# A change to a kernel

A Trainium2 kernel in raw Bass. Each change is traced through the code before it is run; then its result is given, and at the end why.

## The inputs

From the reference program:

~~~python
D_MODEL = 1024
BATCH = 1
SEQ = 2048
DEPTH = 1
PLE_DIM = 256
HEAD_DIM = 64
ATTN_HEADS = 8
KV_HEADS = 2
ATTN_WIDTH = ATTN_HEADS * HEAD_DIM
IDX_HEADS = 4
IDX_DIM = 64
TOPK_MAX = 256
Q_BLOCK = 128
POOL_WINDOWS = (2, 4, 8, 16)
POOL_GROUPS = len(POOL_WINDOWS)
POOL_WIDTH = D_MODEL - ATTN_WIDTH
POOL_GROUP_DIM = POOL_WIDTH // POOL_GROUPS
MIX_WIDTH = ATTN_WIDTH + POOL_WIDTH
D_FF = 4 * D_MODEL
ROPE_THETA = 500000.0
ROT_DIM = HEAD_DIM // 4
EPS = 1e-6
ATTN_SCALE = HEAD_DIM ** -0.5
IDX_SCALE = IDX_DIM ** -0.5
IN_WIDTHS = (ATTN_HEADS * HEAD_DIM,
             KV_HEADS * HEAD_DIM,
             KV_HEADS * HEAD_DIM,
             IDX_HEADS * IDX_DIM,
             IDX_DIM,
             IDX_HEADS,
             POOL_WIDTH)
IN_WIDTH = sum(IN_WIDTHS)
IN_SPLITS = tuple(int(v) for v in np.cumsum(IN_WIDTHS)[:-1])
kernel_name = "hybrid_dsa_pool_parallel_block"
_drawn_inputs = setup_inputs
def setup_inputs(seed: int = 0) -> dict:
    key = jax.random.key(seed)
    ks = jax.random.split(key, 20)
    f32 = jnp.float32
    def nrm(k, shape, fan_in):
        return jax.random.normal(k, shape, f32) * (fan_in ** -0.5)
    def gain(k, n):
        return 1.0 + 0.05 * jax.random.normal(k, (DEPTH, n), f32)
    x = jax.random.normal(ks[0], (BATCH, SEQ, D_MODEL), f32)
    p = jax.random.normal(ks[1], (DEPTH, BATCH, SEQ, PLE_DIM), f32)
    offset = jax.random.randint(ks[2], (BATCH, 1), 0, 4096, dtype=jnp.int32)
    positions = (offset + jnp.arange(SEQ, dtype=jnp.int32)[None, :]).astype(jnp.int32)
    return {
        "x": x,
        "p": p,
        "positions": positions,
        "g_mix_pre": gain(ks[3], D_MODEL),
        "w_in": nrm(ks[4], (DEPTH, D_MODEL, IN_WIDTH), D_MODEL),
        "w_pool": nrm(ks[5], (DEPTH, POOL_GROUPS, POOL_GROUP_DIM, POOL_GROUP_DIM), POOL_GROUP_DIM),
        "pool_scale": 1.0 + 0.1 * jax.random.normal(ks[6], (DEPTH, POOL_WIDTH), f32),
        "w_o": nrm(ks[7], (DEPTH, MIX_WIDTH, D_MODEL), MIX_WIDTH),
        "g_mix_post": gain(ks[8], D_MODEL),
        "g_mlp_pre": gain(ks[9], D_MODEL),
        "w_up": nrm(ks[10], (DEPTH, D_MODEL, D_FF), D_MODEL),
        "w_down": nrm(ks[11], (DEPTH, D_FF, D_MODEL), D_FF),
        "g_mlp_post": gain(ks[12], D_MODEL),
        "w_ple_gate": nrm(ks[13], (DEPTH, D_MODEL, D_MODEL), D_MODEL),
        "w_ple_proj": nrm(ks[14], (DEPTH, PLE_DIM, D_MODEL), PLE_DIM),
        "g_ple_post": gain(ks[15], D_MODEL),
    }
def setup_inputs(seed=0):
    import zlib
    import numpy as np
    out = dict(_drawn_inputs(seed))
    spreads = {}
    factors = {}
    for name, (base, spread) in spreads.items():
        noise = np.random.default_rng([zlib.crc32(name.encode()), seed]).standard_normal(out[name].shape)
        drawn = base * np.exp(spread * noise) if base else spread * noise
        out[name] = __import__('jax').numpy.asarray(drawn.astype(out[name].dtype))
    for name, factor in factors.items():
        out[name] = (out[name] * factor).astype(out[name].dtype)
    return out
~~~

## The kernel

This version passes the check below. Parts that the changes do not touch are left out, as marked.

~~~python
from contextlib import ExitStack
import numpy as np
import concourse.bass as bass
from concourse import mybir
P = 128
F32 = mybir.dt.float32
F32R = mybir.dt.float32r
I32 = mybir.dt.int32
ALU = mybir.AluOpType
ACT = mybir.ActivationFunctionType
AX_X = mybir.AxisListType.X
HEAD = 64
Q_HEADS = 8
KV_HEADS = 2
IDX_HEADS = 4
KEEP = 256
WINDOWS = (2, 4, 8, 16)
HALO = 16
ROT_HALF = 8
THETA = 500000.0
EPS = 1e-6
MASKED = -1.0e30
TAKEN = -3.0e38
ROUND = 12582912.0
TWO_PI = (6.28125, 1.9340515136718750e-3, 2 * np.pi - 6.28125 - 1.9340515136718750e-3)
PI_SAFE = 3.1415925
TILES = 16
STEPS = [(0, 1, P, 2 * P)] + [(i, 2, P * (i + 2), P * (i + 3)) for i in range(1, TILES - 1, 2)] + [(TILES - 1, 1, TILES * P, 0)]
def blocks_of(keys):
    tiles = keys // P
    n = -(-tiles // 4)
    cuts = [tiles * b // n * P for b in range(n + 1)]
    return [(lo, hi - lo) for lo, hi in zip(cuts, cuts[1:])]
class Count:
    def __init__(self, per_group):
        self.per = per_group
        self.before = [sum(per_group[g] * STEPS[g][1] for g in range(n)) for n in range(len(STEPS))]
    def at(self, g, t, k):
        return self.before[g] + t * self.per[g] + k
def hybrid_block(nc, x, p, positions, g_mix_pre, w_in, w_pool, pool_scale, w_o, g_mix_post,
                 g_mlp_pre, w_up, w_down, g_mlp_post, w_ple_gate, w_ple_proj, g_ple_post, out):
    S, D = x.shape[1], x.shape[2]
    T = S // P
    K = D // P
    W_IN = w_in.shape[2]
    FF = w_up.shape[2]
    PLE = p.shape[3]
    KP = PLE // P
    G = len(WINDOWS)
    Z_A, Z_B = 512, 1024
    Z_POOL = W_IN - G * P
    Z_C = Z_POOL - Z_B
    CH = 512
    CT = CH // P
    NCH = S // CH
    FT = FF // P
    QUARTERS = 4
    QF = FT // QUARTERS
    PIECES = 2 * FT
    AHEAD = 3
    ZB = Q_HEADS + IDX_HEADS + 2 * (KV_HEADS + 1)
    NQ = Q_HEADS + IDX_HEADS
    assert (S, D, T, K, FT) == (2048, 1024, 16, 8, 32) and Z_C == HEAD + IDX_HEADS
    h2_dram = nc.dram_tensor("h2_scratch", [S, D], F32, kind="Internal").ap()
    hnT_dram = nc.dram_tensor("hnT_scratch", [P, K, S], F32, kind="Internal").ap()
    q_dram = nc.dram_tensor("q_scratch", [S, NQ * HEAD], F32, kind="Internal").ap()
    pool_dram = nc.dram_tensor("pool_scratch", [P, G, S], F32, kind="Internal").ap()
    with ExitStack() as ctx:
        def alloc(stack):
            return lambda name, shape, dt=F32: stack.enter_context(nc.sbuf_tensor(name, shape, dt))
        def sem(name):
            return ctx.enter_context(nc.semaphore(name))
        bank = ctx.enter_context(nc.psum_tensor("bank", [P, 8, 512], F32))
# ... lines 74 to 112 left out
        sbB = alloc(tile_stack)
        wo_sb = sbB("wo_sb", [P, K, D])
        score = sbB("score", [P, S])
        work = sbB("work", [P, S])
        probs = sbB("probs", [P, 2, S])
        relu = sbB("relu", [P, 2, 512])
        probsT = sbB("probsT", [P, 2, 512])
        mask = sbB("mask", [P, S])
        q_t = sbB("q_t", [P, NQ, 2, HEAD])
        q_parts = sbB("q_parts", [P, NQ, P], F32R)
        mixT_t = sbB("mixT_t", [P, K, P])
        o_sb = sbB("o_sb", [P, Q_HEADS, HEAD])
        x_t = sbB("x_t", [P, D])
        h2_t = sbB("h2_t", [P, D])
        hn2_t = sbB("hn2_t", [P, D])
        hn2T_t = sbB("hn2T_t", [P, K, P])
        g_post_row = sbB("g_post_row", [P, D])
        top8 = sbB("top8", [P, 8])
        block_max = sbB("block_max", [P, 2, 4])
        neg_max = sbB("neg_max", [P, Q_HEADS])
        denom = sbB("denom", [P, Q_HEADS])
        inv_denom = sbB("inv_denom", [P, Q_HEADS])
        ssB = sbB("ssB", [P, 4])
        msB = sbB("msB", [P, 2])
# ... lines 137 to 190 left out
        mixer_step = sem("mixer_step")
# ... lines 192 to 201 left out
        qi_hi = sem("qi_hi")
        qi_lo = sem("qi_lo")
        tail_ld = sem("tail_ld")
        idx_ps = sem("idx_ps")
        relu_rdy = sem("relu_rdy")
        score_step = sem("score_step")
        top_step = sem("top_step")
        mask_rdy = sem("mask_rdy")
        s_ps = sem("s_ps")
        masked_s = sem("masked_s")
        negmax_rdy = sem("negmax_rdy")
        exp_rdy = sem("exp_rdy")
        pT_ps = sem("pT_ps")
# ... lines 215 to 256 left out
        out_st = sem("out_st")
        x_tiles = x[0].rearrange("(t p) d -> t p d", p=P)
        out_tiles = out[0].rearrange("(t p) d -> t p d", p=P)
        top_blocks = [len(blocks_of(g[3])) if g[3] > KEEP else 0 for g in STEPS]
        idx_n = Count([IDX_HEADS * n for n in top_blocks])
        score_n = Count([IDX_HEADS * n + 1 if n else 0 for n in top_blocks])
        top_n = Count([2 * KEEP // 8 + 1 if n else 0 for n in top_blocks])
        head_n = Count([Q_HEADS * len(blocks_of(g[2])) for g in STEPS])
        UP = ((0, 1), (4, 5))
        DOWN = (((4, 5, 6, 7), (0, 1, 2, 3)), ((0, 1, 2, 3), (4, 5, 6, 7)))
        HN = 4
        KS = K // HN
        def split4(ap):
            return ap.rearrange("p (a b) -> p a b", b=P)
        def piece_width(p):
            return P if p % (2 * QF) < QF else 512
        def raw_piece(p):
            load = w_raw[:, p // 2 % 2, :]
            if piece_width(p) == P:
                return load.rearrange("p (k f) -> p k f", f=2 * P)[:, :, (p % 2) * P:(p % 2 + 1) * P]
            return load.rearrange("p (a d) -> p a d", d=512)[:, (p % 2) * 2:(p % 2) * 2 + 2, :]
        def over(cols, width):
            return cols.unsqueeze(2).to_broadcast([P, cols.shape[1], width])
        def twice(ap):
            heads = ap.rearrange("p (a d) -> p a d", d=HEAD)
            return heads.unsqueeze(2).to_broadcast([P, heads.shape[1], 2, HEAD])
        block = ctx.enter_context(nc.Block())
        @block.sync
        def _(sp):
            def row_over_partitions(dst, src):
                return sp.dma_start(dst, src.to_broadcast([P, D]))
            sp.dma_start(pos_i[:], positions[0].rearrange("(t p) -> p t", p=P),
# ... lines 289 to 293 left out
            def load_x(i, u):
                sp.dma_start(x_in[:, u, :], x_tiles[i]).then_inc(x_ld[u], 16)
            def hold():
                sp.nop(nofuse=True)
# ... lines 298 to 410 left out
        def _(pool):
            pool.memset(ident[:], 0.0).then_inc(setup_step, 1)
            pool.memset(causal[:], 0.0).then_inc(setup_step, 1)
            pool.memset(zp[:, :, 0:HALO], 0.0).then_inc(setup_step, 1)
            pool.memset(minus_half[:], -0.5).then_inc(setup_step, 1)
            for n in range(ROT_HALF):
                f = np.float32(THETA) ** np.float32(-2.0 * n / (2 * ROT_HALF))
                pool.memset(freq[:, n:n + 1], float(f)).then_inc(setup_step, 1)
            for g, w in enumerate(WINDOWS):
                pool.memset(edge[:, g, :], 1.0).then_inc(setup_step, 1)
            pool.wait_ge(setup_step, 4 + ROT_HALF + G)
            for g, w in enumerate(WINDOWS):
                for t in range(w - 1):
                    pool.memset(edge[:, g, t:t + 1], float(w) / (t + 1)).then_inc(const_rdy, 1)
            pool.affine_select(out=ident[:], in_=ident[:], compare_op=ALU.not_equal, fill=1.0, base=0,
                               pattern=[[-1, P]], channel_multiplier=1).then_inc(const_rdy, 1)
            pool.affine_select(out=causal[:], in_=causal[:], compare_op=ALU.is_ge, fill=MASKED, base=P,
                               pattern=[[-1, 384]], channel_multiplier=1).then_inc(const_rdy, 1)
            pool.wait_ge(const_rdy, sum(WINDOWS) - G + 2)
            def inv_root(i, u):
                pool.wait_ge(ms_rdy, i + 1)
                nc.gpsimd.tensor_tensor(rstd[:, u:u + 1], ms[:, u:u + 1], minus_half[:], ALU.pow).then_inc(rstd_rdy, 1)
            STEPS = 10
            def mixer(i, first):
                pool.wait_ge(zp_ev, i + 1)
                if not first:
                    pool.wait_ge(y_ps, i)
                W = HALO + P
                done = [0]
                def link(ins):
                    done[0] += 1
                    ins.then_inc(mixer_step, 1)
                    pool.wait_ge(mixer_step, i * STEPS + done[0])
                sums = [sum_a, sum_b, sum_a, sum_b]
                src = zp
                for g in range(G):
                    lo, sh = 2 ** (g + 1) - 1, 2 ** g
                    link(nc.gpsimd.tensor_tensor(sums[g][:, g:G, lo:W], src[:, g:G, lo:W],
                                                 src[:, g:G, lo - sh:W - sh], ALU.add))
                    src = sums[g]
                if first:
                    for g in range(G):
                        edged = sums[g][:, g, HALO:2 * HALO]
                        nc.gpsimd.tensor_tensor(edged, edged, edge[:, g, :], ALU.mult).then_inc(edge_step, 1)
                    pool.wait_ge(edge_step, G)
                for g, w in enumerate(WINDOWS):
                    pool.nop(nofuse=True)
                    link(nc.gpsimd.tensor_scalar(r_pool[:, g, :], sums[g][:, g, HALO:W], 1.0 / w, None, ALU.mult))
                link(nc.gpsimd.tensor_tensor(r_pool[:], r_pool[:], zp[:, :, HALO:W], ALU.subtract))
                pool.nop(nofuse=True)
                link(nc.gpsimd.tensor_copy(zp[:, :, 0:HALO], zp[:, :, P:P + HALO]))
# ... lines 462 to 472 left out
            mixer(T - 1, False)
            def tail_roots(i):
                for n in range(2):
                    pool.wait_ge(msB_rdy, 2 * i + n + 1)
                    nc.gpsimd.tensor_tensor(rstdB[:, n:n + 1], msB[:, n:n + 1], minus_half[:],
                                            ALU.pow).then_inc(rstdB_rdy, 1)
            with pool.Fori(0, T) as i:
                tail_roots(i)
            with pool.Fori(0, NCH) as c:
                for n in range(2 * CT):
                    pool.wait_ge(msC_rdy, 2 * CT * c + n + 1)
                    nc.gpsimd.tensor_tensor(rstdC[:, n:n + 1], msC[:, n:n + 1], minus_half[:],
                                            ALU.pow).then_inc(rstdC_rdy, 1)
        @block.scalar
        def _(act):
            act.wait_ge(turns_rdy, 1)
            nc.scalar.activation(trig[:], turns[:], ACT.Sin).then_inc(trig_rdy, 1)
            def evacuate_z(i, u, stored):
# ... lines 491 to 494 left out
                nc.scalar.activation(zb[:, 0:8, :], bank[:, 2, :].rearrange("p (a d) -> p a d", d=HEAD),
                                     ACT.Copy, scale=HEAD ** -0.5).then_inc(za_ev, 1)
                act.wait_ge(zb_ps, i + 1)
                nc.scalar.copy(zb[:, 12:16, :].rearrange("p (a e) d -> p a e d", e=2), twice(bank[:, 3, 0:128])).then_inc(zb_ev, 1)
# ... lines 499 to 504 left out
            def evacuate_pool(i, first):
                act.wait_ge(zp_ps, i + 1)
                if not first:
                    act.wait_ge(mixer_step, 10 * i)
                nc.scalar.copy(zp[:, :, HALO:], split4(bank[:, 5, :])).then_inc(zp_ev, 1)
            def evacuate_k(i):
                act.wait_ge(kT_ps, i + 1)
                nc.scalar.copy(k_hi[:, :, bass.ts(i, P)], split4(bank[:, 6, 0:3 * P])).then_inc(k_hi_ev, 1)
# ... lines 513 to 534 left out
            def split_queries(i, indexer):
                if indexer:
                    act.wait_ge(qiT_ps, i)
                    nc.scalar.copy(q_parts[:, Q_HEADS:, :], split4(bank[:, 2, :])).then_inc(qi_hi, 1)
                act.wait_ge(qT_ps, i + 1)
                for n in range(2):
                    nc.scalar.copy(q_parts[:, 4 * n:4 * n + 4, :], split4(bank[:, 5 + n, :])).then_inc(q_hi, 1)
            def idx_relu(g, t):
                n = 0
                for o, w in blocks_of(STEPS[g][3]):
                    for h in range(IDX_HEADS):
                        act.wait_ge(idx_ps, idx_n.at(g, t, n + 1))
                        if n >= 2:
                            act.wait_ge(score_step, score_n.at(g, t, n - 1))
                        nc.scalar.activation(relu[:, n % 2, 0:w], bank[:, n % 2, 0:w], ACT.Relu).then_inc(relu_rdy, 1)
                        n += 1
            def tail(i):
                act.wait_ge(oT_ps, i + 1)
                nc.scalar.copy(mixT_t[:, 0:4, :], split4(bank[:, 5, :])).then_inc(mixT_rdy, 1)
                for n in range(2):
                    act.wait_ge(wo_ps, i + 1)
                    nc.scalar.activation(hn2_t[:, n * 512:(n + 1) * 512], bank[:, n, :], ACT.Square,
                                         scale=float(D) ** -0.5, accum_out=ssB[:, n:n + 1]).then_inc(ssB_rdy, 1)
                act.wait_ge(h2_step, 3 * i + 3)
                nc.scalar.activation(hn2_t[:], h2_t[:], ACT.Square, scale=float(D) ** -0.5,
                                     accum_out=ssB[:, 2:3]).then_inc(ssB_rdy, 1)
            def attend(g, t, i):
                keys = STEPS[g][2]
                blks = blocks_of(keys)
                nb = len(blks)
                def exp(h):
                    act.wait_ge(negmax_rdy, Q_HEADS * i + h + 1)
                    nc.scalar.activation(probs[:, h % 2, 0:keys], probs[:, h % 2, 0:keys], ACT.Exp,
                                         bias=neg_max[:, h:h + 1], accum_out=denom[:, h:h + 1]).then_inc(exp_rdy, 1)
                exp(0)
                for h in range(Q_HEADS):
                    if h + 1 < Q_HEADS:
                        exp(h + 1)
                    for b, (o, w) in enumerate(blks):
                        m = h * nb + b
                        act.wait_ge(pT_ps, head_n.at(g, t, m + 1))
                        if m >= 2:
                            act.wait_ge(pv_ps, head_n.at(g, t, m - 1))
                        nc.scalar.copy(probsT[:, m % 2, 0:w], bank[:, 5 + m % 2, 0:w]).then_inc(pT_ev, 1)
            def attn_step(g, t, i):
                split_queries(i, top_blocks[g] > 0)
                if top_blocks[g]:
                    idx_relu(g, t)
                if g > 0:
                    tail(i - 1)
                attend(g, t, i)
            for g, (i0, n, _, _) in enumerate(STEPS):
                if g < 2 or n == 1:
                    for t in range(n):
                        attn_step(g, t, i0 + t)
                else:
                    with act.Fori(0, n) as t:
                        attn_step(g, t, i0 + t)
            tail(T - 1)
            def mlp_chunk(c, first):
                def split(p):
                    if p >= PIECES:
                        return
                    act.wait_ge(raw_ld[p // 2 % 2], 16 * (PIECES // 4 * c + p // 4 + 1))
                    if p >= 4 or not first:
                        act.wait_ge(piece_used, PIECES * c + p - 3)
                    nc.scalar.copy(w_hi[:, p % 4, :].rearrange("p (k f) -> p k f", f=piece_width(p)), raw_piece(p)).then_inc(w_hi_rdy, 1)
                split(0)
                act.wait_ge(hn2T_ld, 16 * c + 16)
                for n in range(HN):
                    ks = slice(KS * n, KS * (n + 1))
                    nc.scalar.copy(hn_hi[:, ks, :], hn_lo[:, ks, :].bitcast(F32)).then_inc(hn_hi_rdy, 1)
                for p in range(1, AHEAD):
                    split(p)
                for n in range(2):
                    act.wait_ge(pT2_ps, 2 * c + n + 1)
                    nc.scalar.copy(pT[:, n, :], bank[:, (3, 7)[n], :]).then_inc(pT2_ev, 1)
                for q in range(QUARTERS):
                    for f in range(QF):
                        split(2 * QF * q + f + AHEAD)
                        F = QF * q + f
                        act.wait_ge(piece_used, PIECES * c + 2 * QF * q + f + 1)
                        if F >= 2 or not first:
                            act.wait_ge(hid_step, 2 * (FT * c + F - 1))
                        nc.scalar.activation(square[:, f % 2, :], bank[:, UP[q % 2][f % 2], :], ACT.Relu).then_inc(relu2_step, 1)
                        act.wait_ge(relu2_step, 2 * (FT * c + F) + 1)
                        nc.scalar.activation(square[:, f % 2, :], square[:, f % 2, :], ACT.Square).then_inc(relu2_step, 1)
                    for d in range(QF):
                        split(2 * QF * q + QF + d + AHEAD)
                for a in range(CT):
                    act.wait_ge(down_ev, 2 * CT * QUARTERS * (c + 1) - CT + a + 1)
                    if a > 0:
                        act.wait_ge(ssC_rdy, 3 * CT * c + a)
                    nc.scalar.activation(junk[:], y[:, a, :], ACT.Square, scale=float(D) ** -0.5,
                                         accum_out=ssC[:, a:a + 1]).then_inc(ssC_rdy, 1)
                for a in range(CT):
                    i = CT * c + a
                    act.wait_ge(out_step, 2 * i)
                    for n in range(2):
                        act.wait_ge(gate_ps, 2 * i + n + 1)
                        nc.scalar.activation(sig[:, n * 512:(n + 1) * 512], bank[:, (2, 4)[n], :],
                                             ACT.Sigmoid).then_inc(sig_rdy, 1)
                    for n in range(2):
                        act.wait_ge(ge_rdy, 2 * i + n + 1)
                        nc.scalar.activation(junk[:, n * 512:(n + 1) * 512], sig[:, n * 512:(n + 1) * 512], ACT.Square,
                                             scale=float(D) ** -0.5, accum_out=ssC[:, CT + n:CT + n + 1]).then_inc(ssC_rdy, 1)
                    act.wait_ge(out_step, 2 * i + 2)
                    act.dma_start(out[0, bass.ts(i, P), :], out_t[:]).then_inc(out_st, 16)
# ... lines 643 to 646 left out
        def _(dve):
# ... lines 648 to 650 left out
            def link(ins):
                done[0] += 1
                ins.then_inc(rot_setup, 1)
                dve.wait_ge(rot_setup, done[0])
# ... lines 655 to 669 left out
            def norm(i, u):
                dve.wait_ge(ss_rdy, i + 1)
                nc.vector.tensor_scalar(ms[:, u:u + 1], ss[:, u:u + 1], EPS, None, ALU.add).then_inc(ms_rdy, 1)
                dve.wait_ge(rstd_rdy, i + 1)
                nc.vector.tensor_scalar(xn[:], x_in[:, u, :], rstd[:, u:u + 1], None, ALU.mult).then_inc(xn_rdy, 1)
# ... lines 675 to 684 left out
            def evacuate_y(i):
                dve.wait_ge(y_ps, i + 1)
                dve.wait_ge(pool_st, 16 * i)
                nc.vector.tensor_tensor(y_pool[:], split4(bank[:, 0, :]), over(pool_scale_col[:], P), ALU.mult).then_inc(y_ev, 1)
# ... lines 689 to 719 left out
            def weigh_scores(g, t, i):
                keys = STEPS[g][3]
                n = 0
                for o, w in blocks_of(keys):
                    for h in range(IDX_HEADS):
                        dve.wait_ge(relu_rdy, idx_n.at(g, t, n + 1))
                        dst, wh = score[:, o:o + w], w_idx[:, i, h:h + 1]
                        if h == 0:
                            nc.vector.tensor_scalar(dst, relu[:, n % 2, 0:w], wh, None, ALU.mult).then_inc(score_step, 1)
                        else:
                            dve.wait_ge(score_step, score_n.at(g, t, n))
                            nc.vector.scalar_tensor_tensor(out=dst, in0=relu[:, n % 2, 0:w], scalar=wh, in1=dst,
                                                           op0=ALU.mult, op1=ALU.add).then_inc(score_step, 1)
                        n += 1
                dve.wait_ge(score_step, score_n.at(g, t, n))
                last = score[:, keys - 2 * P:keys]
                nc.vector.tensor_tensor(last, last, causal[:, bass.ds(P - P * t, 2 * P)], ALU.add).then_inc(score_step, 1)
                dve.wait_ge(score_step, score_n.at(g, t, n + 1))
            def take_top(g, t, rounds):
                keys = STEPS[g][3]
                for r in rounds:
                    src = score if r == 0 else work
                    dve.nop(nofuse=True)
                    nc.vector.max(top8[:], src[:, 0:keys]).then_inc(top_step, 1)
                    dve.wait_ge(top_step, top_n.at(g, t, 2 * r + 1))
                    dve.nop(nofuse=True)
                    nc.vector.match_replace(work[:, 0:keys], top8[:], src[:, 0:keys], TAKEN).then_inc(top_step, 1)
                    dve.wait_ge(top_step, top_n.at(g, t, 2 * r + 2))
            def mask_rest(g, t):
                keys = STEPS[g][3]
                nc.vector.tensor_tensor(work[:, 0:keys], work[:, 0:keys], score[:, 0:keys], ALU.is_equal).then_inc(top_step, 1)
                dve.wait_ge(top_step, top_n.at(g, t, KEEP // 4 + 1))
                nc.vector.tensor_scalar(mask[:, 0:keys], work[:, 0:keys], MASKED, None, ALU.mult).then_inc(mask_rdy, 1)
            def residual(i):
                dve.wait_ge(ssB_rdy, 3 * i + 2)
                nc.vector.tensor_scalar(msB[:, 0:1], ssB[:, 0:1], ssB[:, 1:2], EPS, ALU.add, ALU.add).then_inc(msB_rdy, 1)
                dve.wait_ge(rstdB_rdy, 2 * i + 1)
                dve.wait_ge(h2_st, 16 * i)
                for n in range(2):
                    cols = slice(n * 512, (n + 1) * 512)
                    nc.vector.scalar_tensor_tensor(out=h2_t[:, cols], in0=bank[:, n, :], scalar=rstdB[:, 0:1],
                                                   in1=g_post_row[:, cols], op0=ALU.mult, op1=ALU.mult).then_inc(h2_step, 1)
                dve.wait_ge(h2_step, 3 * i + 2)
                dve.wait_ge(tail_ld, 32 * i + 32)
                nc.vector.tensor_tensor(h2_t[:], h2_t[:], x_t[:], ALU.add).then_inc(h2_step, 1)
            def normalise(i):
                dve.wait_ge(ssB_rdy, 3 * i + 3)
                nc.vector.tensor_scalar(msB[:, 1:2], ssB[:, 2:3], EPS, None, ALU.add).then_inc(msB_rdy, 1)
                dve.wait_ge(rstdB_rdy, 2 * i + 2)
                nc.vector.tensor_scalar(hn2_t[:], h2_t[:], rstdB[:, 1:2], None, ALU.mult).then_inc(hn2_rdy, 1)
            def evacuate_hn2T(i):
                dve.wait_ge(hn2T_ps, i + 1)
                dve.wait_ge(hn2T_st, 16 * i)
                for n in range(2):
                    nc.vector.tensor_tensor(hn2T_t[:, 4 * n:4 * n + 4, :], split4(bank[:, 5 + n, :]),
                                            over(g_mlp_col[:, 4 * n:4 * n + 4], P), ALU.mult).then_inc(hn2T_rdy, 1)
            def mask_head(g, t, i, h):
                blks = blocks_of(STEPS[g][2])
                nb = len(blks)
                dve.wait_ge(pT_ps, head_n.at(g, t, max(h - 1, 0) * nb))
                for b, (o, w) in enumerate(blks):
                    m = h * nb + b
                    dve.wait_ge(s_ps, head_n.at(g, t, m + 1))
                    dve.nop(nofuse=True)
                    nc.vector.tensor_tensor_reduce(out=probs[:, h % 2, o:o + w], in0=bank[:, 2 + m % 3, 0:w],
                                                   in1=mask[:, o:o + w], scale=1.0, scalar=TAKEN, op0=ALU.add,
                                                   op1=ALU.max, accum_out=block_max[:, h % 2, b:b + 1]).then_inc(masked_s, 1)
                dve.wait_ge(masked_s, head_n.at(g, t, (h + 1) * nb))
                nc.vector.tensor_reduce(neg_max[:, h:h + 1], block_max[:, h % 2, 0:nb], AX_X, ALU.max,
                                        negate=True).then_inc(negmax_rdy, 1)
            def outputs(g, t, i):
                dve.wait_ge(pv_ps, head_n.at(g, t, head_n.per[g]))
                nc.vector.reciprocal(inv_denom[:], denom[:]).then_inc(invden_rdy, 1)
                dve.wait_ge(invden_rdy, i + 1)
                nc.vector.tensor_tensor(o_sb[:], bank[:, 7, :].rearrange("p (h d) -> p h d", d=HEAD),
                                        over(inv_denom[:], HEAD), ALU.mult).then_inc(o_rdy, 1)
            def split_queries(i, indexer):
                low = slice(P // 2, P)
                if indexer:
                    dve.wait_ge(qi_hi, i)
                    part = q_parts[low, Q_HEADS:, :]
                    nc.vector.tensor_tensor(part, split4(bank[low, 2, :]), part.bitcast(F32), ALU.subtract).then_inc(qi_lo, 1)
                dve.wait_ge(q_hi, 2 * i + 2)
                for n in range(2):
                    part = q_parts[low, 4 * n:4 * n + 4, :]
                    nc.vector.tensor_tensor(part, split4(bank[low, 5 + n, :]), part.bitcast(F32), ALU.subtract).then_inc(q_lo, 1)
            def attn_step(g, t, i):
                picking = top_blocks[g] > 0
                rounds = range(KEEP // 8 if picking else 0)
                split_queries(i, picking)
                if picking:
                    weigh_scores(g, t, i + 1)
                if g > 0:
                    residual(i - 1)
                take_top(g, t, rounds[:2])
                if g > 0:
                    normalise(i - 1)
                take_top(g, t, rounds[2:5])
                if g > 0:
                    evacuate_hn2T(i - 1)
                take_top(g, t, rounds[5:8])
                for h in range(Q_HEADS):
                    mask_head(g, t, i, h)
                    take_top(g, t, rounds[8 + 3 * h:11 + 3 * h])
                if picking:
                    mask_rest(g, t)
                elif STEPS[g][3]:
                    nc.vector.tensor_copy(mask[:, 0:2 * P], causal[:, 0:2 * P]).then_inc(mask_rdy, 1)
                outputs(g, t, i)
            dve.wait_ge(mixer_step, 10 * T)
            dve.wait_ge(const_rdy, sum(WINDOWS) - G + 2)
            dve.wait_ge(q_st[0], 8 * T)
            dve.wait_ge(q_st[1], 8 * T)
            dve.wait_ge(pool_st, 16 * T)
            dve.wait_ge(wo_ld, 16 * (K + 1))
            nc.vector.memset(mask[:], MASKED).then_inc(mask_rdy, 1)
            dve.wait_ge(mask_rdy, 1)
            nc.vector.tensor_copy(mask[:, 0:P], causal[:, P:2 * P]).then_inc(mask_rdy, 1)
            dve.wait_ge(mask_rdy, 2)
            for g, (i0, n, _, _) in enumerate(STEPS):
                if g < 2 or n == 1:
                    for t in range(n):
                        attn_step(g, t, i0 + t)
                        dve.wait_ge(mask_rdy, min(i0 + t + 3, T + 1))
                else:
                    with dve.Fori(0, n) as t:
# ... lines 846 to 852 left out
            def mlp_chunk(c, first):
                def split(p):
                    if p >= PIECES:
                        return
                    dve.wait_ge(w_hi_rdy, PIECES * c + p + 1)
                    out_p, hi_p = (w[:, p % 4, :].rearrange("p (k f) -> p k f", f=piece_width(p)) for w in (w_lo, w_hi))
                    nc.vector.tensor_tensor(out_p, raw_piece(p), hi_p.bitcast(F32), ALU.subtract).then_inc(w_lo_rdy, 1)
# ... lines 860 to 880 left out
                for q in range(QUARTERS):
                    for f in range(QF):
# ... lines 883 to 885 left out
                        F = QF * q + f
# ... lines 887 to 931 left out
        def _(pe):
# ... lines 933 to 992 left out
            def turn_queries(i, indexer):
                if indexer:
                    pe.wait_ge(qi_ld, 32 * i)
                    for h in range(IDX_HEADS):
                        last = nc.tensor.transpose(bank[:, 2, h * P:(h + 1) * P],
                                                   q_t[:, Q_HEADS + h].rearrange("p e d -> p (e d)"), ident[:])
                    last.then_inc(qiT_ps, 1)
                pe.wait_ge(q_ld, 32 * i + 32)
                for h in range(Q_HEADS):
                    last = nc.tensor.transpose(bank[:, 5 + h // 4, (h % 4) * P:(h % 4 + 1) * P],
                                               q_t[:, h].rearrange("p e d -> p (e d)"), ident[:])
                last.then_inc(qT_ps, 1)
            def exact_product(dst, q, key, o, w):
                nc.tensor.matmul(dst, q_parts[:, q, :], k_hi[:, key, o:o + w], start=True, stop=False)
                return nc.tensor.matmul(dst, q_parts[:, q, :], k_lo[:, key, o:o + w], start=False, stop=True)
            def index(g, t, i):
                pe.wait_ge(qi_lo, i)
                n = 0
                for o, w in blocks_of(STEPS[g][3]):
                    for h in range(IDX_HEADS):
                        if n >= 2:
                            pe.wait_ge(relu_rdy, idx_n.at(g, t, n - 1))
                        exact_product(bank[:, n % 2, 0:w], Q_HEADS + h, 2, o, w).then_inc(idx_ps, 1)
                        n += 1
                pe.wait_ge(relu_rdy, idx_n.at(g, t, n))
            def output_projection(i):
                pe.wait_ge(o_rdy, i + 1)
# ... lines 1020 to 1027 left out
            def transpose_hn2(i):
                pe.wait_ge(hn2_rdy, i + 1)
                transposes((5, 6), hn2_t, hn2T_ps)
                pe.wait_ge(hn2T_rdy, 2 * i + 2)
            def attend(g, t, i):
                keys = STEPS[g][2]
                blks = blocks_of(keys)
                nb = len(blks)
                def scores(h):
                    for b, (o, w) in enumerate(blks):
                        m = h * nb + b
                        if m >= 3:
                            pe.wait_ge(masked_s, head_n.at(g, t, m - 2))
                        exact_product(bank[:, 2 + m % 3, 0:w], h, h // (Q_HEADS // KV_HEADS), o, w).then_inc(s_ps, 1)
                def weigh(h, b):
                    o, w = blks[b]
                    m = h * nb + b
                    kv = h // (Q_HEADS // KV_HEADS)
                    pe.wait_ge(pT_ev, head_n.at(g, t, m + 1))
                    for a in range(w // P):
                        kt = o // P + a
                        last = nc.tensor.matmul(bank[:, 7, h * HEAD:(h + 1) * HEAD], probsT[:, m % 2, a * P:(a + 1) * P],
                                                values[:, kt, HEAD * kv:HEAD * (kv + 1)],
                                                start=(kt == 0), stop=(kt == keys // P - 1))
                    last.then_inc(pv_ps, 1)
                scores(0)
                for h in range(Q_HEADS):
                    if h + 1 < Q_HEADS:
                        scores(h + 1)
                    pe.wait_ge(exp_rdy, Q_HEADS * i + h + 1)
                    for b, (o, w) in enumerate(blks):
                        m = h * nb + b
                        if m >= 2:
                            pe.wait_ge(pT_ev, head_n.at(g, t, m - 1))
                        for a in range(w // P):
                            last = nc.tensor.transpose(bank[:, 5 + m % 2, a * P:(a + 1) * P],
                                                       probs[:, h % 2, o + a * P:o + (a + 1) * P], ident[:])
                        last.then_inc(pT_ps, 1)
                        if b > 0:
                            weigh(h, b - 1)
                    weigh(h, nb - 1)
            def attn_step(g, t, i):
                turn_queries(i, top_blocks[g] > 0)
                if top_blocks[g]:
                    index(g, t, i)
                pe.wait_ge(q_lo, 2 * i + 2)
                if g > 0:
                    output_projection(i - 1)
                    transpose_hn2(i - 1)
                attend(g, t, i)
# ... lines 1078 to 1087 left out
            def split_product(dst, lhs, rhs, first, last):
                for n, (a, b) in enumerate(((0, 0), (0, 1), (1, 0))):
                    ins = nc.tensor.matmul(dst, lhs[a], rhs[b], start=(first and n == 0), stop=(last and n == 2))
                return ins
# ... lines 1092 to 1152 left out
_INS = ["x", "p", "positions", "g_mix_pre", "w_in", "w_pool", "pool_scale", "w_o", "g_mix_post",
        "g_mlp_pre", "w_up", "w_down", "g_mlp_post", "w_ple_gate", "w_ple_proj", "g_ple_post"]
def kernel(**inputs):
# ... lines 1156 to 1159 left out
    for name in _INS:
        a = np.ascontiguousarray(inputs[name])
        arrays[f"in_{name}"] = a
        args.append(nc.dram_tensor(f"in_{name}", a.shape, mybir.dt.from_np(a.dtype), kind="ExternalInput").ap())
    shape = arrays["in_x"].shape
    args.append(nc.dram_tensor("out_h", shape, F32, kind="ExternalOutput").ap())
# ... lines 1166 to 1169 left out
~~~

## The check

Each version is built for the chip and then run in the instruction-level simulator with its race detector on. The run must end, and the outputs must be finite and agree with the reference within bounds. A version can fail by a data race, a semaphore race, a deadlock, NaN or inf, wrong values, a read of memory that it has not written, or a refusal by the build. The simulator fills memory that was never written with NaN and refuses most reads of bytes that still belong to an earlier tile.

## Change 1, to the kernel above

~~~diff
--- before.py
+++ after.py
@@ -20,7 +20,7 @@
 THETA = 500000.0
 EPS = 1e-6
 MASKED = -1.0e30
-TAKEN = -3.0e38
+LEAST = -3.0e38
 ROUND = 12582912.0
 TWO_PI = (6.28125, 1.9340515136718750e-3, 2 * np.pi - 6.28125 - 1.9340515136718750e-3)
 PI_SAFE = 3.1415925
@@ -31,6 +31,11 @@
     n = -(-tiles // 4)
     cuts = [tiles * b // n * P for b in range(n + 1)]
     return [(lo, hi - lo) for lo, hi in zip(cuts, cuts[1:])]
+ROUNDS = 32
+PICK = 1 + 4 * ROUNDS + 8
+ROUND_CUTS = (0, 2, 5, 8, 12, 16, 20, 24, 28, 32, 32, 32)
+def counted_by_act(keys):
+    return keys // P // 2 * P
 class Count:
     def __init__(self, per_group):
         self.per = per_group
@@ -118,6 +123,7 @@
         relu = sbB("relu", [P, 2, 512])
         probsT = sbB("probsT", [P, 2, 512])
         mask = sbB("mask", [P, S])
+        kept = sbB("kept", [P, S])
         q_t = sbB("q_t", [P, NQ, 2, HEAD])
         q_parts = sbB("q_parts", [P, NQ, P], F32R)
         mixT_t = sbB("mixT_t", [P, K, P])
@@ -127,7 +133,14 @@
         hn2_t = sbB("hn2_t", [P, D])
         hn2T_t = sbB("hn2T_t", [P, K, P])
         g_post_row = sbB("g_post_row", [P, D])
-        top8 = sbB("top8", [P, 8])
+        threshold = sbB("threshold", [P, 1], I32)
+        flip = sbB("flip", [P, 1], I32)
+        next_up = sbB("next_up", [P, 1], I32)
+        toggled = sbB("toggled", [P, 1], I32)
+        too_few = sbB("too_few", [P, 1])
+        at_least = sbB("at_least", [P, 1])
+        below = sbB("below", [P, 1])
+        above = sbB("above", [P, 1])
         block_max = sbB("block_max", [P, 2, 4])
         neg_max = sbB("neg_max", [P, Q_HEADS])
         denom = sbB("denom", [P, Q_HEADS])
@@ -205,7 +218,9 @@
         idx_ps = sem("idx_ps")
         relu_rdy = sem("relu_rdy")
         score_step = sem("score_step")
-        top_step = sem("top_step")
+        pick_step = sem("pick_step")
+        below_rdy = sem("below_rdy")
+        raised = sem("raised")
         mask_rdy = sem("mask_rdy")
         s_ps = sem("s_ps")
         masked_s = sem("masked_s")
@@ -260,7 +275,9 @@
         top_blocks = [len(blocks_of(g[3])) if g[3] > KEEP else 0 for g in STEPS]
         idx_n = Count([IDX_HEADS * n for n in top_blocks])
         score_n = Count([IDX_HEADS * n + 1 if n else 0 for n in top_blocks])
-        top_n = Count([2 * KEEP // 8 + 1 if n else 0 for n in top_blocks])
+        pick_n = Count([PICK if n else 0 for n in top_blocks])
+        raised_n = Count([1 if n else 0 for n in top_blocks])
+        round_n = Count([ROUNDS if n else 0 for n in top_blocks])
         head_n = Count([Q_HEADS * len(blocks_of(g[2])) for g in STEPS])
         UP = ((0, 1), (4, 5))
         DOWN = (((4, 5, 6, 7), (0, 1, 2, 3)), ((0, 1, 2, 3), (4, 5, 6, 7)))
@@ -268,6 +285,8 @@
         KS = K // HN
         def split4(ap):
             return ap.rearrange("p (a b) -> p a b", b=P)
+        def rounds_of(part):
+            return range(ROUND_CUTS[part], ROUND_CUTS[part + 1])
         def piece_width(p):
             return P if p % (2 * QF) < QF else 512
         def raw_piece(p):
@@ -430,7 +449,7 @@
             def inv_root(i, u):
                 pool.wait_ge(ms_rdy, i + 1)
                 nc.gpsimd.tensor_tensor(rstd[:, u:u + 1], ms[:, u:u + 1], minus_half[:], ALU.pow).then_inc(rstd_rdy, 1)
-            STEPS = 10
+            MIXER_STEPS = 10
             def mixer(i, first):
                 pool.wait_ge(zp_ev, i + 1)
                 if not first:
@@ -440,7 +459,7 @@
                 def link(ins):
                     done[0] += 1
                     ins.then_inc(mixer_step, 1)
-                    pool.wait_ge(mixer_step, i * STEPS + done[0])
+                    pool.wait_ge(mixer_step, i * MIXER_STEPS + done[0])
                 sums = [sum_a, sum_b, sum_a, sum_b]
                 src = zp
                 for g in range(G):
@@ -476,8 +495,22 @@
                     pool.wait_ge(msB_rdy, 2 * i + n + 1)
                     nc.gpsimd.tensor_tensor(rstdB[:, n:n + 1], msB[:, n:n + 1], minus_half[:],
                                             ALU.pow).then_inc(rstdB_rdy, 1)
-            with pool.Fori(0, T) as i:
-                tail_roots(i)
+            def raise_threshold(g, t):
+                pool.wait_ge(pick_step, pick_n.at(g, t, 4 + 4 * ROUNDS))
+                nc.gpsimd.tensor_tensor(threshold[:], threshold[:], toggled[:], ALU.add).then_inc(raised, 1)
+            for g, (i0, n, _, _) in enumerate(STEPS):
+                def attn_step(t):
+                    if g > 0:
+                        tail_roots(i0 + t - 1)
+                    if top_blocks[g]:
+                        raise_threshold(g, t)
+                if g < 2 or n == 1:
+                    for t in range(n):
+                        attn_step(t)
+                else:
+                    with pool.Fori(0, n) as t:
+                        attn_step(t)
+            tail_roots(T - 1)
             with pool.Fori(0, NCH) as c:
                 for n in range(2 * CT):
                     pool.wait_ge(msC_rdy, 2 * CT * c + n + 1)
@@ -548,13 +581,24 @@
                             act.wait_ge(score_step, score_n.at(g, t, n - 1))
                         nc.scalar.activation(relu[:, n % 2, 0:w], bank[:, n % 2, 0:w], ACT.Relu).then_inc(relu_rdy, 1)
                         n += 1
-            def tail(i):
+            def count_below(g, t, rounds):
+                if not top_blocks[g]:
+                    return
+                n = counted_by_act(STEPS[g][3])
+                for k in rounds:
+                    act.wait_ge(pick_step, pick_n.at(g, t, 1 + 4 * k))
+                    if k > 0:
+                        act.wait_ge(below_rdy, round_n.at(g, t, k))
+                    nc.scalar.activation(relu[:].rearrange("p a b -> p (a b)")[:, 0:n], score[:, 0:n], ACT.Sign, scale=-1.0,
+                                         bias=threshold[:].bitcast(F32), accum_out=below[:]).then_inc(below_rdy, 1)
+            def tail_sums(i):
                 act.wait_ge(oT_ps, i + 1)
                 nc.scalar.copy(mixT_t[:, 0:4, :], split4(bank[:, 5, :])).then_inc(mixT_rdy, 1)
                 for n in range(2):
                     act.wait_ge(wo_ps, i + 1)
                     nc.scalar.activation(hn2_t[:, n * 512:(n + 1) * 512], bank[:, n, :], ACT.Square,
                                          scale=float(D) ** -0.5, accum_out=ssB[:, n:n + 1]).then_inc(ssB_rdy, 1)
+            def tail_norm(i):
                 act.wait_ge(h2_step, 3 * i + 3)
                 nc.scalar.activation(hn2_t[:], h2_t[:], ACT.Square, scale=float(D) ** -0.5,
                                      accum_out=ssB[:, 2:3]).then_inc(ssB_rdy, 1)
@@ -568,9 +612,11 @@
                                          bias=neg_max[:, h:h + 1], accum_out=denom[:, h:h + 1]).then_inc(exp_rdy, 1)
                 exp(0)
                 for h in range(Q_HEADS):
-                    if h + 1 < Q_HEADS:
-                        exp(h + 1)
+                    rounds = rounds_of(3 + h)
                     for b, (o, w) in enumerate(blks):
+                        count_below(g, t, rounds[len(rounds) * b // nb:len(rounds) * (b + 1) // nb])
+                        if b == nb - 1 and h + 1 < Q_HEADS:
+                            exp(h + 1)
                         m = h * nb + b
                         act.wait_ge(pT_ps, head_n.at(g, t, m + 1))
                         if m >= 2:
@@ -581,7 +627,10 @@
                 if top_blocks[g]:
                     idx_relu(g, t)
                 if g > 0:
-                    tail(i - 1)
+                    tail_sums(i - 1)
+                    tail_norm(i - 1)
+                for part in range(3):
+                    count_below(g, t, rounds_of(part))
                 attend(g, t, i)
             for g, (i0, n, _, _) in enumerate(STEPS):
                 if g < 2 or n == 1:
@@ -590,7 +639,8 @@
                 else:
                     with act.Fori(0, n) as t:
                         attn_step(g, t, i0 + t)
-            tail(T - 1)
+            tail_sums(T - 1)
+            tail_norm(T - 1)
             def mlp_chunk(c, first):
                 def split(p):
                     if p >= PIECES:
@@ -735,20 +785,65 @@
                 last = score[:, keys - 2 * P:keys]
                 nc.vector.tensor_tensor(last, last, causal[:, bass.ds(P - P * t, 2 * P)], ALU.add).then_inc(score_step, 1)
                 dve.wait_ge(score_step, score_n.at(g, t, n + 1))
-            def take_top(g, t, rounds):
+            def search(g, t, rounds):
+                if not top_blocks[g]:
+                    return
                 keys = STEPS[g][3]
-                for r in rounds:
-                    src = score if r == 0 else work
-                    dve.nop(nofuse=True)
-                    nc.vector.max(top8[:], src[:, 0:keys]).then_inc(top_step, 1)
-                    dve.wait_ge(top_step, top_n.at(g, t, 2 * r + 1))
-                    dve.nop(nofuse=True)
-                    nc.vector.match_replace(work[:, 0:keys], top8[:], src[:, 0:keys], TAKEN).then_inc(top_step, 1)
-                    dve.wait_ge(top_step, top_n.at(g, t, 2 * r + 2))
-            def mask_rest(g, t):
+                n = counted_by_act(keys)
+                limit = threshold[:].bitcast(F32)
+                def at(k):
+                    return pick_n.at(g, t, k)
+                for k in rounds:
+                    if k == 0:
+                        nc.vector.memset(threshold[:], 0).then_inc(pick_step, 1)
+                    dve.wait_ge(pick_step, at(1 + 4 * k))
+                    nc.vector.tensor_scalar(work[:, n:keys], score[:, n:keys], limit, n / 2 - KEEP, ALU.is_ge, ALU.add,
+                                            accum_out=at_least[:]).then_inc(pick_step, 1)
+                    dve.wait_ge(pick_step, at(2 + 4 * k))
+                    dve.wait_ge(below_rdy, round_n.at(g, t, k + 1))
+                    nc.vector.scalar_tensor_tensor(out=too_few[:], in0=below[:], scalar=0.5, in1=at_least[:],
+                                                   op0=ALU.mult, op1=ALU.is_gt).then_inc(pick_step, 1)
+                    dve.wait_ge(pick_step, at(3 + 4 * k))
+                    if k == 0:
+                        nc.vector.tensor_scalar(flip[:], too_few[:], -1.0, None, ALU.mult).then_inc(pick_step, 1)
+                        dve.wait_ge(pick_step, at(4))
+                        nc.vector.tensor_scalar(threshold[:], flip[:], 1 << 30, None, ALU.bitwise_xor).then_inc(pick_step, 1)
+                    else:
+                        nc.vector.tensor_scalar(toggled[:], too_few[:], float(2 ** (31 - k)), float(2 ** (31 - k) // 2),
+                                                ALU.mult, ALU.add).then_inc(pick_step, 1)
+                        dve.wait_ge(pick_step, at(4 + 4 * k))
+                        nc.vector.tensor_tensor(threshold[:], threshold[:], toggled[:], ALU.bitwise_xor).then_inc(pick_step, 1)
+            def settle(g, t):
                 keys = STEPS[g][3]
-                nc.vector.tensor_tensor(work[:, 0:keys], work[:, 0:keys], score[:, 0:keys], ALU.is_equal).then_inc(top_step, 1)
-                dve.wait_ge(top_step, top_n.at(g, t, KEEP // 4 + 1))
+                dve.wait_ge(pick_step, pick_n.at(g, t, 1 + 4 * ROUNDS))
+                nc.vector.tensor_scalar(work[:, 0:keys], score[:, 0:keys], threshold[:].bitcast(F32), 0.0, ALU.is_gt, ALU.add,
+                                        accum_out=above[:]).then_inc(pick_step, 1)
+                nc.vector.tensor_scalar(next_up[:], flip[:], 2.0, 1.0, ALU.mult, ALU.add).then_inc(pick_step, 1)
+                dve.wait_ge(pick_step, pick_n.at(g, t, 3 + 4 * ROUNDS))
+                nc.vector.scalar_tensor_tensor(out=toggled[:], in0=above[:], scalar=float(KEEP), in1=next_up[:],
+                                               op0=ALU.is_ge, op1=ALU.mult).then_inc(pick_step, 1)
+            def select(g, t):
+                keys = STEPS[g][3]
+                base = 4 + 4 * ROUNDS
+                limit = threshold[:].bitcast(F32)
+                dve.wait_ge(raised, raised_n.at(g, t, 1))
+                nc.vector.tensor_scalar(work[:, 0:keys], score[:, 0:keys], limit, 0.0, ALU.is_gt, ALU.add,
+                                        accum_out=above[:]).then_inc(pick_step, 1)
+                dve.wait_ge(pick_step, pick_n.at(g, t, base + 1))
+                nc.vector.tensor_scalar(work[:, 0:keys], score[:, 0:keys], limit, None, ALU.is_equal).then_inc(pick_step, 1)
+                dve.wait_ge(pick_step, pick_n.at(g, t, base + 2))
+                nc.vector.tensor_tensor_scan(kept[:, 0:keys], work[:, 0:keys], work[:, 0:keys], above[:],
+                                             ALU.add, ALU.max).then_inc(pick_step, 1)
+                dve.wait_ge(pick_step, pick_n.at(g, t, base + 3))
+                nc.vector.scalar_tensor_tensor(out=work[:, 0:keys], in0=kept[:, 0:keys], scalar=float(KEEP), in1=work[:, 0:keys],
+                                               op0=ALU.is_gt, op1=ALU.mult).then_inc(pick_step, 1)
+            def write_mask(g, t):
+                keys = STEPS[g][3]
+                base = 8 + 4 * ROUNDS
+                dve.wait_ge(pick_step, pick_n.at(g, t, base))
+                nc.vector.scalar_tensor_tensor(out=work[:, 0:keys], in0=score[:, 0:keys], scalar=threshold[:].bitcast(F32),
+                                               in1=work[:, 0:keys], op0=ALU.is_lt, op1=ALU.add).then_inc(pick_step, 1)
+                dve.wait_ge(pick_step, pick_n.at(g, t, base + 1))
                 nc.vector.tensor_scalar(mask[:, 0:keys], work[:, 0:keys], MASKED, None, ALU.mult).then_inc(mask_rdy, 1)
             def residual(i):
                 dve.wait_ge(ssB_rdy, 3 * i + 2)
@@ -782,7 +877,7 @@
                     dve.wait_ge(s_ps, head_n.at(g, t, m + 1))
                     dve.nop(nofuse=True)
                     nc.vector.tensor_tensor_reduce(out=probs[:, h % 2, o:o + w], in0=bank[:, 2 + m % 3, 0:w],
-                                                   in1=mask[:, o:o + w], scale=1.0, scalar=TAKEN, op0=ALU.add,
+                                                   in1=mask[:, o:o + w], scale=1.0, scalar=LEAST, op0=ALU.add,
                                                    op1=ALU.max, accum_out=block_max[:, h % 2, b:b + 1]).then_inc(masked_s, 1)
                 dve.wait_ge(masked_s, head_n.at(g, t, (h + 1) * nb))
                 nc.vector.tensor_reduce(neg_max[:, h:h + 1], block_max[:, h % 2, 0:nb], AX_X, ALU.max,
@@ -805,24 +900,26 @@
                     nc.vector.tensor_tensor(part, split4(bank[low, 5 + n, :]), part.bitcast(F32), ALU.subtract).then_inc(q_lo, 1)
             def attn_step(g, t, i):
                 picking = top_blocks[g] > 0
-                rounds = range(KEEP // 8 if picking else 0)
                 split_queries(i, picking)
                 if picking:
                     weigh_scores(g, t, i + 1)
                 if g > 0:
                     residual(i - 1)
-                take_top(g, t, rounds[:2])
+                search(g, t, rounds_of(0))
                 if g > 0:
                     normalise(i - 1)
-                take_top(g, t, rounds[2:5])
+                search(g, t, rounds_of(1))
                 if g > 0:
                     evacuate_hn2T(i - 1)
-                take_top(g, t, rounds[5:8])
+                search(g, t, rounds_of(2))
                 for h in range(Q_HEADS):
                     mask_head(g, t, i, h)
-                    take_top(g, t, rounds[8 + 3 * h:11 + 3 * h])
+                    search(g, t, rounds_of(3 + h))
+                    if picking and h == Q_HEADS - 2:
+                        settle(g, t)
                 if picking:
-                    mask_rest(g, t)
+                    select(g, t)
+                    write_mask(g, t)
                 elif STEPS[g][3]:
                     nc.vector.tensor_copy(mask[:, 0:2 * P], causal[:, 0:2 * P]).then_inc(mask_rdy, 1)
                 outputs(g, t, i)
@@ -1033,8 +1130,11 @@
                 keys = STEPS[g][2]
                 blks = blocks_of(keys)
                 nb = len(blks)
-                def scores(h):
-                    for b, (o, w) in enumerate(blks):
+                def scores(h, which):
+                    for b in which:
+                        if h == Q_HEADS:
+                            return
+                        o, w = blks[b]
                         m = h * nb + b
                         if m >= 3:
                             pe.wait_ge(masked_s, head_n.at(g, t, m - 2))
@@ -1050,10 +1150,10 @@
                                                 values[:, kt, HEAD * kv:HEAD * (kv + 1)],
                                                 start=(kt == 0), stop=(kt == keys // P - 1))
                     last.then_inc(pv_ps, 1)
-                scores(0)
+                early, late = range(nb)[:3], range(nb)[3:]
+                scores(0, range(nb))
                 for h in range(Q_HEADS):
-                    if h + 1 < Q_HEADS:
-                        scores(h + 1)
+                    scores(h + 1, early)
                     pe.wait_ge(exp_rdy, Q_HEADS * i + h + 1)
                     for b, (o, w) in enumerate(blks):
                         m = h * nb + b
@@ -1065,6 +1165,7 @@
                         last.then_inc(pT_ps, 1)
                         if b > 0:
                             weigh(h, b - 1)
+                    scores(h + 1, late)
                     weigh(h, nb - 1)
             def attn_step(g, t, i):
                 turn_queries(i, top_blocks[g] > 0)
~~~

### Trace

**Step 1. The hunks, in order.**
- Constants: `TAKEN` becomes `LEAST`. `ROUNDS = 32`, `PICK = 137`, `ROUND_CUTS` and `counted_by_act` are new.
- SBUF: `kept` [P, S] is added. `top8` goes. Four I32 and four F32 one-column buffers arrive.
- Semaphores: `top_step` goes; `pick_step`, `below_rdy` and `raised` arrive, with `pick_n`, `raised_n` and `round_n`.
- Pool: local `STEPS` becomes `MIXER_STEPS`, and `tail_roots` is interleaved with `raise_threshold`.
- ACT: `count_below` writes `relu` and `below`. `tail` is split in two, and `exp(h + 1)` moves into the block loop.
- DVE: `take_top`/`mask_rest` become `search`, `settle`, `select`, `write_mask`.
- PE: `scores(h + 1)` is split into early (first three blocks) and late.

**Step 2. Names and the split of rounds.** Pool now loops over the module's `STEPS`; the rename removes the local that would hide it. `TAKEN` was used in `match_replace` (gone) and in `mask_head` (now `LEAST`). The cuts give parts 0..2 rounds 0-1, 2-4, 5-7. Part 3+h gives 8-11, 12-15, 16-19, 20-23, 24-27, 28-31 for h = 0..5, then nothing for h = 6, 7. All 32 rounds precede `settle` at h = 6.

**Step 3. Does `pick_step` add up?** The memset makes 1. Round 0 makes 2, 3, 4, 5. Round k starts at `at(1 + 4 * k)`; round 15 waits 61 and ends at 65; round 31 waits 125 and ends at 129. `settle` waits 129, makes 130 and 131, waits 131 and makes 132. Pool waits 4+128 = 132. `select` makes 133 to 136, `write_mask` waits 136 and makes 137 = `PICK`. `below_rdy` gets 32 a step and `raised` one, as their Counts say. Each semaphore has one incrementing engine.

**Step 4. Threshold and its three users.** Can ACT read it during a change? ACT waits `1 + 4 * k`; DVE rewrites it at the end of round k after `dve.wait_ge(below_rdy, round_n.at(g, t, k + 1))`. `below` is rewritten only after the next `pick_step` value, by when DVE's reading instruction has finished. Pool's add follows 132, which comes after `settle`'s read of the limit (130). DVE next touches threshold after `raised`. The next memset comes after the `mask_rdy` wait for t in the static steps. In the Fori steps that wait is in left-out lines, but the final mask write itself waits 137, after the last threshold read.

**Step 5. `relu` as ACT scratch.** The widest n is 2048/128//2*128 = 1024, exactly 2*512; the smallest is 256. Could `weigh_scores` still be reading it? Round 0's memset is issued after DVE waits the last `score_step`, so those reads are done. Next tile's `idx_relu` overwrites it on ACT: round 31's completion is waited by DVE before `mask_head(6)`, whose `negmax_rdy` ACT awaits in `exp(6)`. ACT's reads of `score` are closed by the same `below_rdy` waits.

**Step 6. Same-engine hazards on DVE.** The Trainium skill says the DRAIN does not make a read-after-write safe. `at_least` to `too_few`: wait at(2+4k). `too_few` to `flip`/`toggled`: wait at(3+4k). Those to the xor: at(4+4k). In `settle` two unwaited instructions write `work`/`above` and `next_up`, which are disjoint, and 131 covers both. In `select` each of `above`, `work`, `kept` has its wait; the in-place `work` write follows the scan's completion.

**Step 7. Does the search find the right value?** ACT gives s = below − above over n keys. `0.5 * s > rest + n/2 − 256` means ge − eq/2 < 256, with eq the ties in ACT's half. Round 0 sets 0x40000000, or −1 xor that = 0xBFFFFFFF. Round 1 with too few toggles 2^30 + 2^29: bit 30 is cleared and 29 set. Round 30 decides bit 1 and sets bit 0; round 31 toggles 1 + 0. On the negative side the complement orders the values the same way. All factors are exact in fp32.
Ties can leave the threshold one pattern below the 256th value; then `above >= 256` and `next_up` is +1, or −1 for flip = −1. Ties at zero: 0x80000001 plus −1 is −0.0, which is correct. Pool's add has three int32 operands, which the Trainium skill (GPSIMD Engine Reference) calls an exact wrapping add.

**Step 8. NaN thresholds?** The upward path would need 256 scores above about 1e19 or more. The downward path needs too few above −3.7e19; picked rows have at least 257 visible keys. Scores of −1e30 are never reached. Does not occur.

**Step 9. Operand meanings.** `n / 2 - KEEP` must be the start of the sum under `accum_out`, not a term per element; `tensor_tensor_reduce` with its `scalar` beside a max reduction is the analogous form. The Trainium skill does not say for `tensor_scalar`. The xor immediate is the integer `1 << 30` with int32 tensors; raw-bit mode passes 32-bit patterns. Both remain builder-dependent risks. Pointer scalars are fp32 views, one per instruction.

**Step 10. Selection.** The scan starts at `above` and adds each equal key; the max with a 0/1 value changes nothing. `kept > 256` times equality marks surplus ties, latest indices first to go. `score < threshold` is added, and the two are exclusive. The mask is 0 or −1e30. All `work[0:keys]` is written before use.

**Step 11. Deadlock in attend, nb = 4.** PE issues head 1's blocks 0..2, needing `masked_s` ≥ 4 at most, all from head 0. DVE runs rounds 8-11 before `mask_head(1)`. ACT issues one round per block, the fourth before `exp(1)`. Before it ACT copies blocks 0..2, for which PE needs only `exp(0)` and earlier copies. PE's `weigh(0, 2)` needs copy 2, issued before `exp(1)`. Then late block m = 7 needs `masked_s` ≥ 5, from `mask_head(1)` block 0, whose scores were early. DVE finishes, `exp(1)` runs, copy 3 and `weigh(0, 3)` follow. With nb = 1, as for 384 keys, all four rounds precede `exp(1)` and late is empty. At h = 7 `scores(8, ...)` returns. No cycle.

**Step 12. Tail and Pool order.** ACT's `tail_sums` and `tail_norm` precede the counts; DVE's `residual` precedes search 0, and of ACT's work `normalise` needs only `tail_norm`. Pool serves `tail_roots(i - 1)` then the raise, in DVE's order. g = 0 has neither; after g of tile 15, `tail_roots(15)` closes the sequence: all 16 served.

**Step 13. Space and moved addresses.** `kept` adds 8 KiB. The printed tile-phase buffers sum to about 126 KiB with it; the other allocations are left out, so a total cannot be formed. The helper lines `tail_traffic`, `output_projection` and `transposes` are left out too, so aliasing of moved buffers is not decided here.

**Step 14. Weighing.** No printed line shows a fault. The riskiest new access is ACT's read of `threshold` beside DVE's rewrite, closed by the wait on `round_n.at(g, t, k + 1)`. The residual doubt lies in the sum's starting value, the xor immediate and the unseen space. The forecast is that the version will pass.

Verdict before the run: it passes the check (chance of passing: 77 in 100).

### Result

The version passed the check.

## Why change 1 passed

A near version deadlocked:

~~~text
DeadlockException: Deadlock detected!
simulate(): machine quiescent with 12 timeline(s) still parked — deadlock:
  Core 0: DVE waits for ACT, ACT waits for PE, PE waits for DVE.
  The program has branches, so an instruction said to be still to come may never run.
  Core 0: DVE is stuck at I-11636 (TensorScalarPtr, kernel.py:804): below_rdy (Sem148) is 329 and must be >= 330. ACT I-3926 (Activation, kernel.py:592) adds 1 on each pass of its loop, and ACT is stuck in that loop at I-3994; 63 more instructions would add to it.
[cut]
~~~

From that version to this one:

~~~diff
--- before.py
+++ after.py
@@ -1131,6 +1131,9 @@
                 blks = blocks_of(keys)
                 nb = len(blks)
-                def scores(h):
-                    for b, (o, w) in enumerate(blks):
+                def scores(h, which):
+                    for b in which:
+                        if h == Q_HEADS:
+                            return
+                        o, w = blks[b]
                         m = h * nb + b
                         if m >= 3:
@@ -1148,8 +1151,8 @@
                                                 start=(kt == 0), stop=(kt == keys // P - 1))
                     last.then_inc(pv_ps, 1)
-                scores(0)
+                early, late = range(nb)[:3], range(nb)[3:]
+                scores(0, range(nb))
                 for h in range(Q_HEADS):
-                    if h + 1 < Q_HEADS:
-                        scores(h + 1)
+                    scores(h + 1, early)
                     pe.wait_ge(exp_rdy, Q_HEADS * i + h + 1)
                     for b, (o, w) in enumerate(blks):
@@ -1163,4 +1166,5 @@
                         if b > 0:
                             weigh(h, b - 1)
+                    scores(h + 1, late)
                     weigh(h, nb - 1)
             def attn_step(g, t, i):
~~~

The place most likely to break is the four-block attend. There `search(g, t, rounds_of(3 + h))` stands before `mask_head(h + 1)` and now waits on `below_rdy`. ACT supplies those rounds one per block, between copies that wait on `pT_ps`.

In the near version PE ran all of `scores(h + 1)` before head h's transposes. With nb = 4, block 3 has m = 4h + 7 and waits `masked_s` for 4h + 5, the first block of head h + 1. DVE produces that only after the search.

The message fits the first step with four blocks, 1664 keys. Five earlier picking steps of two tiles give 5 * 64 = 320, and rounds 0 to 8 make 329. DVE needs 330 for round 9. ACT has done round 8 and, by the code, waits for head 0's first transpose. PE likely stands at head 1's block 3; its exact instruction is not in the shown message.

This version keeps only `early` ahead of the transposes. Block 2 needs 4h + 4, all from head h. `scores(h + 1, late)` follows the transposes and `weigh(h, 2)`, whose copy precedes ACT's last round and `exp(h + 1)`. With three blocks no late block exists.

In the kernel before the change `take_top` waited on no other engine. The rule is from the code: an in-order stream must not await a result that depends on its own later work.

The trace in hindsight. Step 11 decided it: it walked the four-block case, placed block m = 7 at `masked_s` ≥ 5, and showed why the block must be late. It did not work through nb = 2 or 3.



Step 14 named the `threshold` rewrite as the riskiest access; that access is well closed, but the near version broke on the PE order instead.

Step 9 left the starting value under `accum_out` and the xor immediate as doubts; the pass settles both for the build and simulator, not for the chip. Step 13's space doubt is settled by the build. Steps 4 (the Fori `mask_rdy` wait) and 13 touched left-out lines.

To carry over. When a change makes one engine's loop wait on per-block work of a second engine, recheck every wait of the third engine that feeds that work, at the largest block count, for a value the first engine produces only after its new wait.
